# A change to a kernel

A Trainium2 kernel in Tile. Each change is traced through the code before it is run; then its result is given, and at the end why.

## The inputs

From the reference program:

~~~python
D_MODEL = 1024
BATCH = 1
SEQ = 512
DEPTH = 1
SC_WIDTH = D_MODEL // 4
SC_GROUPS = 4
SC_KERNEL = 3
SB_HEAD_DIM = 64
SB_HEADS = (D_MODEL // 4) // SB_HEAD_DIM
SB_WIDTH = SB_HEADS * SB_HEAD_DIM
SB_BLOCK = 128
SSM_INNER = D_MODEL // 2
SSM_HEAD_DIM = 64
SSM_HEADS = SSM_INNER // SSM_HEAD_DIM
SSM_GROUPS = 2
SSM_STATE = 64
SSM_CONV = 4
SSM_CHUNK = 256
SSM_CONV_DIM = SSM_INNER + 2 * SSM_GROUPS * SSM_STATE
N_BRANCH = 3
FFN_HIDDEN = -(-8 * D_MODEL // (3 * 256)) * 256
NORM_EPS = 1e-6
N_MOD = 6
PROJ_SIZES = (SC_WIDTH, SC_WIDTH, SC_WIDTH,
              SB_WIDTH, SB_WIDTH, SB_WIDTH,
              SSM_INNER, SSM_CONV_DIM, SSM_HEADS,
              D_MODEL, D_MODEL, D_MODEL)
IN_PROJ = sum(PROJ_SIZES)
kernel_name = "hybrid_shortconv_stickbreak_ssd_block"
_drawn_inputs = setup_inputs
def setup_inputs(seed: int = 0) -> dict:
    key = jax.random.key(seed)
    ks = jax.random.split(key, 24)
    f32 = jnp.float32
    def nrm(k, shape, fan_in):
        return jax.random.normal(k, shape, f32) * (fan_in ** -0.5)
    def gain(k, shape):
        return 1.0 + 0.05 * jax.random.normal(k, shape, f32)
    dt0 = jnp.exp(jax.random.uniform(ks[14], (DEPTH, SSM_HEADS), f32,
                                     jnp.log(1e-3), jnp.log(1e-1)))
    return {
        "x": jax.random.normal(ks[0], (BATCH, SEQ, D_MODEL), f32),
        "c": jax.random.normal(ks[1], (BATCH, D_MODEL), f32),
        "mod_w": nrm(ks[2], (DEPTH, D_MODEL, N_MOD * D_MODEL), D_MODEL),
        "mod_b": 0.02 * jax.random.normal(ks[3], (DEPTH, N_MOD * D_MODEL), f32),
        "g_pre_mix": gain(ks[4], (DEPTH, D_MODEL)),
        "g_post_mix": gain(ks[5], (DEPTH, D_MODEL)),
        "g_pre_ffn": gain(ks[6], (DEPTH, D_MODEL)),
        "g_post_ffn": gain(ks[7], (DEPTH, D_MODEL)),
        "w_in": nrm(ks[8], (DEPTH, D_MODEL, IN_PROJ), D_MODEL),
        "sc_conv_w": nrm(ks[9], (DEPTH, SC_KERNEL, SC_WIDTH), SC_KERNEL),
        "ssm_conv_w": nrm(ks[10], (DEPTH, SSM_CONV, SSM_CONV_DIM), SSM_CONV),
        "ssm_conv_b": 0.02 * jax.random.normal(ks[11], (DEPTH, SSM_CONV_DIM), f32),
        "ssm_dt_bias": dt0 + jnp.log(-jnp.expm1(-dt0)),
        "ssm_a_log": jnp.log(jax.random.uniform(ks[12], (DEPTH, SSM_HEADS), f32, 1.0, 16.0)),
        "ssm_d": 1.0 + 0.1 * jax.random.normal(ks[13], (DEPTH, SSM_HEADS), f32),
        "ssm_norm_w": gain(ks[15], (DEPTH, SSM_INNER)),
        "w_sc_out": nrm(ks[16], (DEPTH, SC_WIDTH, D_MODEL), SC_WIDTH),
        "w_sb_out": nrm(ks[17], (DEPTH, SB_WIDTH, D_MODEL), SB_WIDTH),
        "w_ssm_out": nrm(ks[18], (DEPTH, SSM_INNER, D_MODEL), SSM_INNER),
        "w_o": nrm(ks[19], (DEPTH, D_MODEL, D_MODEL), D_MODEL),
        "w_ffn_in": nrm(ks[20], (DEPTH, D_MODEL, 2 * FFN_HIDDEN), D_MODEL),
        "w_ffn_out": nrm(ks[21], (DEPTH, FFN_HIDDEN, D_MODEL), FFN_HIDDEN),
    }
def setup_inputs(seed=0):
    import zlib
    import numpy as np
    out = dict(_drawn_inputs(seed))
    spreads = {}
    factors = {'ssm_conv_b': 8.0, 'ssm_d': 8.0, 'ssm_norm_w': 5.535}
    for name, (base, spread) in spreads.items():
        noise = np.random.default_rng([zlib.crc32(name.encode()), seed]).standard_normal(out[name].shape)
        drawn = base * np.exp(spread * noise) if base else spread * noise
        out[name] = __import__('jax').numpy.asarray(drawn.astype(out[name].dtype))
    for name, factor in factors.items():
        out[name] = (out[name] * factor).astype(out[name].dtype)
    return out
~~~

## The kernel

This version passes the check below. Parts that the changes do not touch are left out, as marked.

~~~python
from contextlib import ExitStack
import concourse.bass as bass
import concourse.tile as tile
from concourse import mybir
from concourse._compat import with_exitstack
F32 = mybir.dt.float32
FR = mybir.dt.float32r
AF = mybir.ActivationFunctionType
ALU = mybir.AluOpType
PSUM = bass.MemoryType.PSUM
P = 128
T = 512
NTB = T // P
D = 1024
KD = D // P
FFN = 2816
MF = FFN // P
EPS = 1e-6
NT2 = 39
LOOK = 3
LATE = 3
DBG = None
C_SCB, C_SCC, C_SCX = 0, 256, 512
C_Q, C_K, C_V = 768, 1024, 1280
C_Z, C_XBC, C_DT = 1536, 2048, 2816
C_GATE = (2824, 3848, 4872)
@with_exitstack
def hybrid_block(ctx: ExitStack, tc, x, c, mod_w, mod_b, g_pre_mix, g_post_mix, g_pre_ffn,
                 g_post_ffn, w_in, sc_conv_w, ssm_conv_w, ssm_conv_b, ssm_dt_bias, ssm_a_log,
                 ssm_d, ssm_norm_w, w_sc_out, w_sb_out, w_ssm_out, w_o, w_ffn_in, w_ffn_out,
                 out):
    nc = tc.nc
    vec, act, pool, pe = nc.vector, nc.scalar, nc.gpsimd, nc.tensor
    x, out = x[0], out[0]
    mod_w, mod_b, w_in = mod_w[0], mod_b[0], w_in[0]
    w_o, w_ffn_in, w_ffn_out = w_o[0], w_ffn_in[0], w_ffn_out[0]
    w_sc_out, w_sb_out, w_ssm_out = w_sc_out[0], w_sb_out[0], w_ssm_out[0]
    cp = ctx.enter_context(tc.tile_pool(name="cp", bufs=1))
    wp = ctx.enter_context(tc.tile_pool(name="wp", bufs=4))
    sm = ctx.enter_context(tc.tile_pool(name="sm", bufs=2))
    gp = ctx.enter_context(tc.tile_pool(name="gp", bufs=1))
    ps = ctx.enter_context(tc.tile_pool(name="ps", bufs=8, space=PSUM))
    def bank(name):
        return ps.tile([P, 512], F32, tag="bank", name=name)
    def dbg(name, ap):
        if DBG is not None:
            DBG(nc, name, ap)
    def half(hf):
        return slice(hf * 512, hf * 512 + 512)
    def blk(tb):
        return slice(tb * P, (tb + 1) * P)
    act.preload_act_table_set("natural_log_exp_and_others")
    hh = gp.tile([P, KD, T], FR, tag="h_hi", name="hh")
    hl = gp.tile([P, KD, T], FR, tag="h_lo", name="hl")
    ma = ExitStack()
    tp = ma.enter_context(tc.tile_pool(name="tp", bufs=1))
    def t2(name, dt=F32):
        return tp.tile([P, 512], dt, tag="t2", name=name, bufs=NT2)
    c8 = cp.tile([P, KD], F32, name="c8")
    nc.scalar.dma_start(c8, c[0].rearrange("(p r) -> p r", r=KD))
    def raw_tile():
        return wp.tile([P, 2048], F32, tag="wraw", name="wraw", bufs=3)
    def load_start(k):
        mwt = raw_tile().rearrange("p (r j n) -> p r j n", r=KD, j=2)
        for j in range(2):
            nc.sync.dma_start(
                mwt[:, :, j, :],
                mod_w[:, j * D + k * P:j * D + (k + 1) * P].rearrange("(p r) n -> p r n", r=KD))
        return mwt
    mws = {0: load_start(0)}
    xn = [[t2("xn") for _ in range(2)] for _ in range(NTB)]
    for tb in range(NTB):
        for hf in range(2):
            nc.sync.dma_start(xn[tb][hf], x[blk(tb), half(hf)])
    rows = cp.tile([P, P], F32, name="rows")
    R_GMIX, R_MODB, R_SC, R_SSM, R_CB, R_NW = 0, 8, 32, 38, 62, 68
    early = ((R_GMIX, g_pre_mix), (R_MODB, mod_b[0:2 * D].unsqueeze(0)))
    late = ((R_SC, sc_conv_w[0]), (R_SSM, ssm_conv_w[0]), (R_CB, ssm_conv_b),
            (R_NW, ssm_norm_w))
    def load_rows(eng, parts):
        for r0, src in parts:
            s2 = src.rearrange("a (r q) -> (a r) q", q=P)
            r0 = r0 + 32 if r0 >= 32 else r0
            eng.dma_start(rows[r0:r0 + s2.shape[0], :], s2)
    load_rows(nc.scalar, early)
    eps_c = cp.tile([P, 1], F32, name="eps_c")
    pool.memset(eps_c, EPS)
    one_c = cp.tile([P, 1], F32, name="one_c")
    pool.memset(one_c, 1.0)
    ident = cp.tile([P, P], F32, name="ident")
    pool.memset(ident, 0.0)
    pool.affine_select(out=ident, in_=ident, compare_op=ALU.not_equal, fill=1.0, base=0,
                       pattern=[[-1, P]], channel_multiplier=1)
    ones = cp.tile([P, P], F32, name="ones")
    pool.memset(ones, 1.0)
    onesr = cp.tile([P, P], FR, name="onesr")
    pool.memset(onesr.bitcast(F32), 1.0)
    load_rows(nc.gpsimd, late)
    dtb = cp.tile([P, 8], F32, name="dtb")
    nc.gpsimd.dma_start(dtb, ssm_dt_bias[0].partition_broadcast(P))
    aneg = cp.tile([P, 8], F32, name="aneg")
    nc.gpsimd.dma_start(aneg, ssm_a_log[0].partition_broadcast(P))
    dsk = cp.tile([P, 8], F32, name="dsk")
    nc.gpsimd.dma_start(dsk, ssm_d[0].partition_broadcast(P))
    sc8 = cp.tile([P, KD], F32, name="sc8")
    act.activation(sc8, c8, AF.Exp, scale=-1.0)
    vec.tensor_scalar(sc8, sc8, 1.0, None, op0=ALU.add)
    vec.reciprocal(sc8, sc8)
    vec.tensor_tensor(sc8, sc8, c8, ALU.mult)
    def rstd_from(dst, ssum, n):
        act.activation(dst, ssum, AF.Ln, scale=1.0 / n, bias=eps_c)
        act.activation(dst, dst, AF.Exp, scale=-0.5)
    def split(hi, lo, src):
        act.copy(hi, src)
        vec.tensor_tensor(lo, src, hi.bitcast(F32), ALU.subtract)
    def mm3(o, whi, wlo, xhi, xlo, start, stop):
        pe.matmul(o, whi, xhi, start=start, stop=False)
        pe.matmul(o, whi, xlo, start=False, stop=False)
        pe.matmul(o, wlo, xhi, start=False, stop=stop)
    def sigm(dst, src):
        act.activation(dst, src, AF.Exp, scale=-1.0)
        act.activation(dst, dst, AF.Ln, bias=one_c)
        act.activation(dst, dst, AF.Exp, scale=-1.0)
    chunks, pieces, raws = [], [], []
    at = {"dma": 0, "split": 0, "use": 0, "raw": 0}
    def w_cols(src, c0, n=256):
        chunks.append(("cols", [[(0, KD, src[:, c0:c0 + n])]], n, n // P))
    def w_rows(src, k0, nk, fs, ncol):
        chunks.append(("rows", [[(0, nk, src[k0 * P:(k0 + nk) * P, fs])]], ncol,
                       nk * ncol // 1024))
    def load_chunk():
# ... lines 132 to 141 left out
        if kind == "mod":
            raws.append(got[0])
        for j in range(npc):
            for raw in got:
                pieces.append((kind, raw, ncol, j))
    def split_piece():
        while at["split"] >= len(pieces):
            load_chunk()
        kind, raw, ncol, j = pieces[at["split"]]
        n = {"cols": P, "v": 264, "rows": ncol}[kind]
        nk = {"cols": KD, "v": 2, "rows": 1024 // n}[kind]
        hi = wp.tile([P, 1024], FR, tag="whi", name="whi")[:, 0:nk * n]
        lo = wp.tile([P, 1024], FR, tag="wlo", name="wlo")[:, 0:nk * n]
# ... lines 155 to 157 left out
        if kind == "cols":
            split(hi, lo, raw[:, :, blk(j)])
        else:
            split(hi[:, :, 0:ncol], lo[:, :, 0:ncol], raw[:, ks, :])
        if kind == "v":
            split(hi[:, :, 256:264], lo[:, :, 256:264], wdr[:, ks, :])
        pieces[at["split"]] = (hi, lo)
        at["split"] += 1
    def piece():
        i = at["use"]
        at["use"] += 1
        while at["split"] < min(i + LOOK, n_pieces):
            split_piece()
        return pieces[i]
    def mod_chunk():
        i = at["raw"]
        at["raw"] += 1
        while len(raws) <= i:
            load_chunk()
        return raws[i]
    def mod_acc(acc, mw):
        vec.tensor_scalar(acc, mw[:, 0], sc8[:, 0:1], None, op0=ALU.mult)
        for r in range(1, KD):
            vec.scalar_tensor_tensor(acc, mw[:, r], sc8[:, r:r + 1], acc, op0=ALU.mult,
                                     op1=ALU.add)
    pv = bank("pv")
    pe.transpose(pv[:, 0:24], rows[0:24, :], ident[0:24, 0:24])
    V = cp.tile([P, 72], F32, name="V")
    vec.tensor_copy(V[:, 0:24], pv[:, 0:24])
    b1p = cp.tile([P, KD], F32, name="b1p")
    vec.tensor_scalar(b1p, V[:, R_MODB + 8:R_MODB + 16], 1.0, None, op0=ALU.add)
    def start_mod(k):
        mwt = mws.pop(k)
        acc = t2("smacc").rearrange("p (a n) -> p a n", a=2)
        mw2 = mwt.rearrange("p r j n -> p r (j n)")
        for r in range(KD):
            if r < 2:
                vec.tensor_scalar(acc[:, r, :], mw2[:, r], sc8[:, r:r + 1], None, op0=ALU.mult)
            else:
                vec.scalar_tensor_tensor(acc[:, r % 2, :], mw2[:, r], sc8[:, r:r + 1],
                                         acc[:, r % 2, :], op0=ALU.mult, op1=ALU.add)
        out_ = sm.tile([P, 256], F32, tag="macc", name="macc")
        vec.tensor_tensor(out_, acc[:, 0, :], acc[:, 1, :], ALU.add)
        return out_
    accs = {0: start_mod(0)}
    ss = sm.tile([P, NTB, 2], F32, name="ss1", bufs=1)
    rs = sm.tile([P, NTB], F32, name="rs1", bufs=1)
    for tb in range(NTB):
        for hf in range(2):
            sq = t2("sqx")
            act.activation(sq, xn[tb][hf], AF.Square, accum_out=ss[:, tb, hf:hf + 1])
        vec.tensor_tensor(rs[:, tb:tb + 1], ss[:, tb, 0:1], ss[:, tb, 1:2], ALU.add)
        rstd_from(rs[:, tb:tb + 1], rs[:, tb:tb + 1], D)
        vec.tensor_scalar(xn[tb][0], xn[tb][0], rs[:, tb:tb + 1], None, op0=ALU.mult)
    NX = 5
    XM = (4, 5, 0, 1, 2)
    px = {m: bank(f"xbc{m}") for m in XM}
    def start_h(k):
        pm = bank("pm")
        for j in range(2):
            pe.matmul(pm[:, j:j + 1], accs[k][:, blk(j)], ones[:, 0:1], start=True, stop=True)
        col = sm.tile([P, 2], F32, tag="mcol", name="mcol")
        vec.tensor_scalar(col[:, 0:1], pm[:, 0:1], V[:, R_MODB + k:R_MODB + k + 1], None,
                          op0=ALU.add)
        vec.tensor_scalar(col[:, 1:2], pm[:, 1:2], b1p[:, k:k + 1],
                          V[:, R_GMIX + k:R_GMIX + k + 1], op0=ALU.add, op1=ALU.mult)
        pt = bank("pt")
        for tb in range(NTB):
            pe.transpose(pt[:, blk(tb)], xn[tb][k // 4][:, blk(k % 4)], ident)
        h32 = t2("h32")
        act.activation(hh[:, k, :], pt, AF.Identity, scale=col[:, 1:2], bias=col[:, 0:1])
        act.activation(h32, pt, AF.Identity, scale=col[:, 1:2], bias=col[:, 0:1])
        vec.tensor_tensor(hl[:, k, :], h32, hh[:, k, :].bitcast(F32), ALU.subtract)
    def start_w(k):
        wr = tp.tile([P, NX * P], F32, tag="wxr", name="wxr", bufs=2)
        nc.sync.dma_start(wr[:, 0:2 * P], w_in[blk(k), C_XBC + 512:C_XBC + 768])
        nc.sync.dma_start(wr[:, 2 * P:], w_in[blk(k), C_XBC:C_XBC + (NX - 2) * P])
        wh = wp.tile([P, NX * P], FR, tag="whi", name="wxh")
        wl = wp.tile([P, NX * P], FR, tag="wlo", name="wxl")
        act.copy(wh, wr)
        pool.tensor_tensor(wl, wr, wh.bitcast(F32), ALU.subtract)
        return wh, wl
    ws = {0: start_w(0)}
    start_h(0)
    for k in range(KD):
        if k + 1 < KD:
            mws[k + 1] = load_start(k + 1)
            ws[k + 1] = start_w(k + 1)
            accs[k + 1] = start_mod(k + 1)
            if k == 1:
                for tb in range(NTB):
                    vec.tensor_scalar(xn[tb][1], xn[tb][1], rs[:, tb:tb + 1], None, op0=ALU.mult)
        wh, wl = ws.pop(k)
        def mms(i):
            mm3(px[XM[i]], wh[:, blk(i)], wl[:, blk(i)], hh[:, k, :], hl[:, k, :], k == 0,
                k == KD - 1)
        for i in range(NX):
            mms(i)
            if i == 2 and k + 1 < KD:
                start_h(k + 1)
    dbg("hh", hh.bitcast(F32))
    pv = bank("pv2")
    pe.transpose(pv[:, 32:72], rows[64:104, :], ident[64:104, 64:104])
    vec.tensor_copy(V[:, 32:72], pv[:, 32:72])
    ut = tp.tile([P, P], F32, name="ut")
    pool.affine_select(out=ut, in_=ones, compare_op=ALU.is_ge, fill=0.0, base=0,
                       pattern=[[1, P]], channel_multiplier=-1)
    negones = tp.tile([P, P], FR, name="negones")
    pool.memset(negones.bitcast(F32), -1.0)
    tmpt = t2("tmpt")
    pool.affine_select(out=tmpt[:, 0:P], in_=negones.bitcast(F32), compare_op=ALU.is_ge, fill=0.0,
                       base=0, pattern=[[-1, P]], channel_multiplier=1)
    negtri = tp.tile([P, P], FR, name="negtri")
    vec.tensor_copy(negtri, tmpt[:, 0:P])
    sel = tp.tile([40, 8, P], FR, name="sel")
    for q in range(2):
        s_ = t2("sel32")
        s4 = s_[0:40].rearrange("p (h t) -> p h t", h=4)
        pool.memset(s4, 0.0)
        for b in (0, -32):
            pool.affine_select(out=s4, in_=s4, compare_op=ALU.not_equal, fill=1.0,
                               base=b - 4 * q, pattern=[[-1, 4], [0, P]], channel_multiplier=1)
        vec.tensor_copy(sel[:, 4 * q:4 * q + 4, :], s4)
    act.activation(aneg, aneg, AF.Exp)
    vec.tensor_scalar(aneg, aneg, -1.0, None, op0=ALU.mult)
    dcol = cp.tile([P, 4], F32, name="dcol")
    d2 = dsk.rearrange("p (m e) -> p m e", e=2)
    vec.tensor_copy(dcol[0:64, :], d2[0:64, :, 0])
    vec.tensor_copy(dcol[64:128, :], d2[64:128, :, 1])
    x16 = gp.tile([P, 8, T], F32, tag="x16", name="xs")
    xs = [x16[:, m, :] for m in range(6)]
    vt = [x16[:, 6 + m, :] for m in range(2)]
    def ssm_conv(m, src):
        xp = tp.tile([P, T + 3], F32, tag="xp", name="xp", bufs=2)
        pool.memset(xp[:, 0:3], 0.0)
        act.copy(xp[:, 3:], src)
        cv = t2("cv")
        def wcol(k):
            return V[:, R_SSM + 6 * k + m:R_SSM + 6 * k + m + 1]
        vec.tensor_scalar(cv, xp[:, 3:], wcol(3), V[:, R_CB + m:R_CB + m + 1], op0=ALU.mult,
                          op1=ALU.add)
        for k in (2, 1, 0):
            vec.scalar_tensor_tensor(cv, xp[:, k:k + T], wcol(k), cv, op0=ALU.mult, op1=ALU.add)
        sigm(xs[m], cv)
        pool.tensor_tensor(xs[m], cv, xs[m], ALU.mult)
        dbg(f"xs{m}", xs[m])
    for m in XM:
        ssm_conv(m, px[m])
    def cm_tile(pt, w):
        for k in range(KD):
            mm3(pt, w[0][:, k, :], w[1][:, k, :], hh[:, k, :], hl[:, k, :], k == 0, k == KD - 1)
    def w_mod(part, q4):
        n0 = part * D + q4 * 256
        chunks.append(("mod", [[(0, KD, mod_w[:, n0:n0 + 256])]], 256, 0))
    def w_proj(mp):
        cs = slice(mp * 256, (mp + 1) * 256)
        chunks.append(("cols", [[(0, 2, w_sc_out[:, cs]), (2, 2, w_sb_out[:, cs]),
                                 (4, 4, w_ssm_out[:, cs])]], 256, 2))
    mods = [(p_, q4) for p_ in (2, 3, 4) for q4 in range(4)]
    MODS_AT = (1, 1, 2)
    w_cols(w_in, C_XBC + 384, P)
    chunks.append(("v", [[(0, KD, w_in[:, C_V:C_V + 256])]], 256, 4))
    for c0 in (C_Q, C_K, C_SCC, C_SCX, C_SCB, C_Z, C_Z + 256):
        w_cols(w_in, c0)
    for b in range(3):
        w_cols(w_in, C_GATE[b])
    nm = 0
    for mp in range(4):
        for b in range(3):
            if mp < 3:
                for _ in range(MODS_AT[b]):
                    w_mod(*mods[nm])
                    nm += 1
                w_cols(w_in, C_GATE[b] + (mp + 1) * 256)
        w_proj(mp)
    for _ in range(2):
        for kp in range(4):
            w_rows(w_o, 2 * kp, 2, slice(0, D), D)
    for mp in range(MF // 2):
        chunks.append(("cols", [[(0, KD, w_ffn_in[:, o + mp * 256:o + (mp + 1) * 256])]
                                for o in (0, FFN)], 256, 2))
    for hf in range(2):
        for k0 in range(0, MF, 4):
            w_rows(w_ffn_out, k0, min(4, MF - k0), half(hf), 512)
            if hf == 0 and k0 // 4 < 4:
                w_mod(5, k0 // 4)
    n_pieces = sum(ch[3] * len(ch[1]) for ch in chunks)
    dt = cp.tile([P, NTB, 8], F32, name="dt")
    wdr = cp.tile([P, KD, 8], F32, name="wdr")
    nc.gpsimd.dma_start(wdr, w_in[:, C_DT:C_DT + 8].rearrange("(k p) n -> p k n", p=P))
    px3 = bank("xbc3")
    cm_tile(px3, piece())
    pvts = [bank("pvt") for _ in range(NTB)]
    for k in range(KD):
        if k % 2 == 0:
            vh, vl = piece()
        for tb in range(NTB):
            mm3(pvts[tb][:, 0:264], hh[:, k, blk(tb)], hl[:, k, blk(tb)], vh[:, k % 2, :],
                vl[:, k % 2, :], k == 0, k == KD - 1)
    ssm_conv(3, px3)
    for tb in range(NTB):
        vec.tensor_tensor(dt[:, tb, :], pvts[tb][:, 256:264], dtb, ALU.add)
        act.copy(vt[tb // 2][:, (tb % 2) * 256:(tb % 2) * 256 + 256], pvts[tb][:, 0:256])
    def vblk(tb, h):
        return vt[tb // 2][:, (tb % 2) * 256 + h * 64:(tb % 2) * 256 + h * 64 + 64]
    def small(name):
        return sm.tile([P, NTB, 8], F32, tag="dts", name=name, bufs=4)
# ... lines 365 to 367 left out
    r_ = small("r_")
    vec.tensor_scalar(r_, e_, 2.0, None, op0=ALU.add)
    vec.reciprocal(r_, r_)
    vec.tensor_tensor(r_, r_, e_, ALU.mult)
    r2 = small("r2")
    vec.tensor_tensor(r2, r_, r_, ALU.mult)
    pl = small("pl")
    vec.tensor_scalar(pl, r2, 1.0 / 17.0, None, op0=ALU.mult)
    for n in (15, 13, 11, 9, 7, 5, 3):
        vec.scalar_tensor_tensor(pl, pl, 1.0 / n, r2, op0=ALU.add, op1=ALU.mult)
    vec.scalar_tensor_tensor(pl, pl, 1.0, r_, op0=ALU.add, op1=ALU.mult)
    vec.tensor_scalar(dt, dt, 0.0, None, op0=ALU.max)
    vec.scalar_tensor_tensor(dt, pl, 2.0, dt, op0=ALU.mult, op1=ALU.add)
    dbg("dt", dt)
    av = cp.tile([P, NTB, 8], F32, name="av")
    vec.tensor_tensor(av, dt, aneg.unsqueeze(1).to_broadcast([P, NTB, 8]), ALU.mult)
    qT = [t2("qT") for _ in range(2)]
    kz = [t2("kz") for _ in range(4)]
    for h in range(4):
        o = 64 - (h % 2) * 64
        pool.memset(kz[h][o:o + 64, :], 0.0)
    for m in range(2):
        pq = bank("pq")
# ... lines 391 to 399 left out
    def causal(t_):
        t4 = t_.rearrange("p (h t) -> p h t", h=4)
        pool.affine_select(out=t4, in_=t4, compare_op=ALU.is_gt, fill=0.0, base=0,
                           pattern=[[0, 4], [1, P]], channel_multiplier=-1)
# ... lines 404 to 470 left out
    def v8(t):
        return t.rearrange("p (h d) -> p h d", h=8)
    ys, zs = [], []
    yc16 = gp.tile([P, 8, T], FR, tag="x16", name="yc")
    ych = [yc16[:, m, :] for m in range(4)]
    ycl = [yc16[:, 4 + m, :] for m in range(4)]
    def ssd():
# ... lines 478 to 481 left out
        acs = cp.tile([P, 5, 8], F32, name="acs")
        tot = sm.tile([P, NTB, 8], F32, name="tot", bufs=1)
        vec.tensor_copy(tot, pa[:, 32:64].rearrange("p (a n) -> p a n", a=4))
        vec.tensor_copy(acs[:, 0:4, :], pa[:, 0:32].rearrange("p (a n) -> p a n", a=4))
        for tb in (1, 3):
# ... lines 487 to 489 left out
        for tb in range(NTB):
# ... lines 491 to 500 left out
        for tb in range(2):
            pe.transpose(ptb[:, tb * P:(tb + 1) * P], xs[4][:, tb * P:(tb + 1) * P], ident)
        btok = tp.tile([P, 2, P], F32, name="btok", bufs=1)
        act.copy(btok, ptb[:, 0:256].rearrange("p (a n) -> p a n", a=2))
        pr = bank("pr")
        for tb in range(NTB):
# ... lines 507 to 511 left out
        wend = sm.tile([P, 2, 8], F32, name="wend")
# ... lines 513 to 516 left out
        for tb in range(2):
# ... lines 518 to 574 left out
        def apply(h, py, decs, ce):
# ... lines 576 to 583 left out
            pe.matmul(py[rsl, 256:512], prev[:, h, :], ce[:, 0:256], start=False, stop=True,
                      skip_group_check=True)
            if h % 2:
                m = h // 2
                y = t2("ys")
                vec.scalar_tensor_tensor(y, xs[m], dcol[:, m:m + 1], py, op0=ALU.mult,
                                         op1=ALU.add)
                ys.append(y)
                dbg(f"ys{m}", y)
        queue, py = [], None
        for h in range(8):
            queue.append((h, decays(h)))
            yield
            if len(queue) > 1:
                h0, d = queue.pop(0)
                if h0 % 2 == 0:
                    py = bank("py")
                apply(h0, py, *d)
        apply(7, py, *queue.pop(0)[1])
        yield
        while len(zs) < 4:
            yield
        for g in range(2):
            sqs = []
            for j in range(2):
                m = 2 * g + j
                vec.tensor_tensor(ys[m], ys[m], zs[m], ALU.mult)
                sq = t2("sqy")
                act.activation(sq, ys[m], AF.Square)
                sh, sl = t2("sqh", FR), t2("sql", FR)
                split(sh, sl, sq)
                sqs += [sh, sl]
            yield
            pg = bank("pg")
            for j in range(4):
                pe.matmul(pg, onesr, sqs[j], start=(j == 0), stop=(j == 3))
            rg = t2("rg")
            rstd_from(rg, pg, 256)
            for j in range(2):
                m = 2 * g + j
                vec.scalar_tensor_tensor(ys[m], ys[m], V[:, R_NW + m:R_NW + m + 1], rg,
                                         op0=ALU.mult, op1=ALU.mult)
                split(ych[m], ycl[m], ys[m])
                dbg(f"yc{m}", ys[m])
        yield
    sides = []
    def pump():
        for g in list(sides):
            if next(g, "end") == "end":
                sides.remove(g)
    sides += [attention(), ssd()]
    yah = [t2("yah", FR) for _ in range(2)]
    yal = [t2("yal", FR) for _ in range(2)]
    cvs = []
    for m in range(2):
        p1 = bank("pscc")
        cm_tile(p1, piece())
        cc = t2("cc")
        act.copy(cc, p1)
        cvs.append(cc)
        pump()
    for m in range(2):
        p2 = bank("pscx")
        cm_tile(p2, piece())
        up = tp.tile([P, T + 3], F32, tag="xp", name="up", bufs=2)
        pool.memset(up[:, 0:2], 0.0)
        vec.tensor_tensor(up[:, 2:T + 2], p2, cvs[m], ALU.mult)
        cv = cvs[m]
        def wcol(k):
            return V[:, R_SC + 2 * k + m:R_SC + 2 * k + m + 1]
        vec.tensor_scalar(cv, up[:, 2:T + 2], wcol(2), None, op0=ALU.mult)
        for k in (1, 0):
            vec.scalar_tensor_tensor(cv, up[:, k:k + T], wcol(k), cv, op0=ALU.mult, op1=ALU.add)
        pump()
    for m in range(2):
        p3 = bank("pscb")
        cm_tile(p3, piece())
        vec.tensor_tensor(cvs[m], p3, cvs[m], ALU.mult)
        split(yah[m], yal[m], cvs[m])
        dbg(f"ya{m}", cvs[m])
        pump()
    for m in range(4):
        pz = bank("pzz")
# ... lines 667 to 669 left out
        vec.tensor_tensor(sg, sg, pz, ALU.mult)
        zs.append(sg)
        pump()
    def gate():
        pgt = bank("pgt")
        cm_tile(pgt, piece())
        gt = t2("gate")
        sigm(gt, pgt)
        pump()
        return gt
    gts = [gate() for _ in range(6)]
    while sides:
        pump()
    G1, SH, SC = ([t2(n) for _ in range(2)] for n in ("G1", "SH", "SC"))
    rows_of = {2: (G1, g_post_mix, 0.0), 3: (SH, None, 0.0), 4: (SC, g_pre_ffn, 1.0)}
    def mod_step(part, q4):
        dsts, gain, plus = rows_of[part]
        n0 = part * D + q4 * 256
        if gain is not None and q4 % 2 == 0:
            nc.gpsimd.dma_start(dsts[q4 // 2],
                                gain[0, q4 * 256:q4 * 256 + 512].partition_broadcast(P))
        dst = dsts[q4 // 2][:, (q4 % 2) * 256:(q4 % 2) * 256 + 256]
        brow = sm.tile([1, 256], F32, tag="brow", name="brow", bufs=2)
        nc.gpsimd.dma_start(brow, mod_b[n0:n0 + 256].unsqueeze(0))
        acc = sm.tile([P, 256], F32, tag="macc", name="macc2")
        mod_acc(acc, mod_chunk())
        vec.tensor_tensor(acc[0:1, :], acc[0:1, :], brow, ALU.add)
        ah = sm.tile([P, 256], FR, tag="mah", name="mah", bufs=1)
        al = sm.tile([P, 256], FR, tag="mal", name="mal", bufs=1)
        split(ah, al, acc)
        yield
        pm = bank("pmr")
        pe.matmul(pm[:, 0:256], onesr, ah, start=True, stop=False)
        pe.matmul(pm[:, 0:256], onesr, al, start=False, stop=True)
        if gain is None:
            act.copy(dst, pm[:, 0:256])
        else:
            vec.scalar_tensor_tensor(dst, pm[:, 0:256], plus, dst, op0=ALU.add, op1=ALU.mult)
    def mods_in_turn(steps):
        for st_ in steps:
            yield from mod_step(*st_)
            yield
    mh, ml = [], []
    nm = 0
    for mp in range(4):
        nxt = []
        for b in range(3):
            if mp < 3:
                n = MODS_AT[b]
                sides.append(mods_in_turn(mods[nm:nm + n]))
                nm += n
                nxt += [gate(), gate()]
                while sides:
                    pump()
        for j in range(2):
            m = 2 * mp + j
            hi, lo = piece()
            acc = None
            for b, (k0, nk, bh, bl) in enumerate(((0, 2, yah, yal), (2, 2, ybh, ybl),
                                                  (4, 4, ych, ycl))):
                pb = bank("pbr")
                for k in range(nk):
                    mm3(pb, hi[:, k0 + k, :], lo[:, k0 + k, :], bh[k], bl[k], k == 0,
                        k == nk - 1)
                gt = gts[2 * b + j]
                vec.tensor_tensor(gt, gt, pb, ALU.mult)
                if b:
                    vec.tensor_tensor(gt, gt, acc, ALU.add)
                acc = gt
            mh.append(t2("mh", FR))
            ml.append(t2("ml", FR))
            split(mh[m], ml[m], acc)
            dbg(f"mg{m}", acc)
        gts = nxt
    h2h = gp.tile([P, KD, T], FR, tag="h_hi", name="h2h")
    h2l = gp.tile([P, KD, T], FR, tag="h_lo", name="h2l")
    x1 = gp.tile([P, NTB, D], F32, tag="x16", name="x1")
    for tb in range(NTB):
        nc.gpsimd.dma_start(x1[:, tb, :], x[blk(tb), :])
    def wo_mm(pos, tb, w, k):
        for hf in range(2):
            mm3(pos[hf], mh[k][:, blk(tb)], ml[k][:, blk(tb)], w[0][:, 0, half(hf)],
                w[1][:, 0, half(hf)], k == 0, k == KD - 1)
    def x1_chain(tb, pos):
        st = sm.tile([P, 6], F32, tag="st", name="st", bufs=4)
        for hf in range(2):
            sq = t2("sq2")
            act.activation(sq, pos[hf], AF.Square, accum_out=st[:, hf:hf + 1])
        vec.tensor_tensor(st[:, 0:1], st[:, 0:1], st[:, 1:2], ALU.add)
        rstd_from(st[:, 2:3], st[:, 0:1], D)
        xms = []
        for hf in range(2):
            t_ = t2("t2k")
            xv = x1[:, tb, half(hf)]
            vec.scalar_tensor_tensor(t_, pos[hf], st[:, 2:3], G1[hf], op0=ALU.mult,
                                     op1=ALU.mult)
            vec.tensor_tensor(xv, xv, t_, ALU.add)
            act.activation(t_, xv, AF.Square, accum_out=st[:, 3 + hf:4 + hf])
            xm = t2("xm")
            pool.tensor_tensor(xm, xv, SC[hf], ALU.mult)
            xms.append(xm)
        vec.tensor_tensor(st[:, 3:4], st[:, 3:4], st[:, 4:5], ALU.add)
        rstd_from(st[:, 5:6], st[:, 3:4], D)
        for hf in range(2):
            vec.scalar_tensor_tensor(xms[hf], xms[hf], st[:, 5:6], SH[hf], op0=ALU.mult,
                                     op1=ALU.add)
        return xms
    def h2_tiles(tb, xms):
        for q in range(2):
            pt = bank("pt2")
            for j in range(4):
                pe.transpose(pt[:, blk(j)], xms[q][:, blk(j)], ident)
            p3 = pt.rearrange("p (k t) -> p k t", k=4)
            dst = slice(4 * q, 4 * q + 4)
            act.copy(h2h[:, dst, blk(tb)], p3)
            vec.tensor_tensor(h2l[:, dst, blk(tb)], p3, h2h[:, dst, blk(tb)].bitcast(F32),
                              ALU.subtract)
    todo = []
    for tp2 in range(2):
        tbs = (2 * tp2, 2 * tp2 + 1)
        pos = {tb: [bank("pwo") for _ in range(2)] for tb in tbs}
        ws = {}
# ... lines 792 to 797 left out
        for k in range(KD - LATE, KD):
            ws[k] = piece()
        for tb in tbs:
            for k in range(KD - LATE, KD):
                wo_mm(pos[tb], tb, ws[k], k)
            todo.append((tb, x1_chain(tb, pos[tb])))
    def ffn_mm(pt, w, ts, first, last):
        for k in range(KD):
            mm3(pt[:, ts], w[0][:, k, :], w[1][:, k, :], h2h[:, k, ts], h2l[:, k, ts], k == 0,
                k == KD - 1)
# ... lines 808 to 810 left out
    for i in range(4):
        pf[i], fw[i] = bank("pf"), piece()
        ffn_mm(pf[i], fw[i], lo_t, True, False)
        if i == 1:
            h2_tiles(*todo.pop(0))
    h2_tiles(*todo.pop(0))
    dbg("x1", x1)
    ma.close()
    fp = ctx.enter_context(tc.tile_pool(name="fp", bufs=1))
    fq = ctx.enter_context(tc.tile_pool(name="fq", bufs=2))
    fh = fp.tile([P, MF, T], FR, name="fh")
    fl = fp.tile([P, MF, T], FR, name="fl")
    for i in range(4):
        ffn_mm(pf[i], fw[i], hi_t, False, True)
    for m in range(MF):
        if m < 2:
            pg, pu = pf[2 * m], pf[2 * m + 1]
        else:
            pg, pu = bank("pfg"), bank("pfu")
            for pt in (pg, pu):
                ffn_mm(pt, piece(), all_t, True, True)
        f = fq.tile([P, T], F32, tag="f", name="f")
        sigm(f, pg)
        vec.tensor_tensor(f, f, pg, ALU.mult)
        vec.tensor_tensor(f, f, pu, ALU.mult)
        split(fh[:, m, :], fl[:, m, :], f)
    so = sm.tile([P, NTB, 4], F32, name="so", bufs=1)
    y0 = gp.tile([P, NTB, 512], F32, tag="h_hi", name="y0")
    tt = gp.tile([P, 8, 512], F32, tag="h_lo", name="tt")
    G2 = [tt[:, 0, :], tt[:, 1, :]]
    rows_of[5] = (G2, g_post_ffn, 0.0)
    def fo_mm(o, tb, w, k0):
        for k in range(2):
            mm3(o, fh[:, k0 + k, blk(tb)], fl[:, k0 + k, blk(tb)], w[0][:, k, :], w[1][:, k, :],
                k0 + k == 0, k0 + k == MF - 1)
    NPF = MF // 2
    for hf in range(2):
        acc = [bank(f"pfo{tb}") for tb in range(NTB)]
        ws = {}
        for i in range(NPF - LATE):
            w = piece()
            for tb in range(NTB):
                fo_mm(acc[tb], tb, w, 2 * i)
            if hf == 0:
                if i == 0:
                    sides.append(mods_in_turn([(5, q4) for q4 in range(4)]))
                pump()
        for i in range(NPF - LATE, NPF):
            ws[i] = piece()
        for tb in range(NTB):
            for i in range(NPF - LATE, NPF):
                fo_mm(acc[tb], tb, ws[i], 2 * i)
            act.activation(tt[:, 2 + tb, :], acc[tb], AF.Square, accum_out=so[:, tb, hf:hf + 1])
            if hf == 0:
                vec.tensor_tensor(y0[:, tb, :], acc[tb], G2[0], ALU.mult)
                continue
            xa, xb = x1[:, tb, 0:512], x1[:, tb, 512:1024]
            y1 = tt[:, 6 + tb % 2, :]
            vec.tensor_tensor(y1, acc[tb], G2[1], ALU.mult)
            vec.tensor_tensor(so[:, tb, 2:3], so[:, tb, 0:1], so[:, tb, 1:2], ALU.add)
            rstd_from(so[:, tb, 3:4], so[:, tb, 2:3], D)
            vec.scalar_tensor_tensor(xa, y0[:, tb, :], so[:, tb, 3:4], xa, op0=ALU.mult,
                                     op1=ALU.add)
            nc.sync.dma_start(out[blk(tb), 0:512], xa)
            vec.scalar_tensor_tensor(xb, y1, so[:, tb, 3:4], xb, op0=ALU.mult, op1=ALU.add)
            nc.scalar.dma_start(out[blk(tb), 512:1024], xb)
_INS = ['x', 'c', 'mod_w', 'mod_b', 'g_pre_mix', 'g_post_mix', 'g_pre_ffn', 'g_post_ffn', 'w_in',
        'sc_conv_w', 'ssm_conv_w', 'ssm_conv_b', 'ssm_dt_bias', 'ssm_a_log', 'ssm_d',
        'ssm_norm_w', 'w_sc_out', 'w_sb_out', 'w_ssm_out', 'w_o', 'w_ffn_in', 'w_ffn_out']
_OUTS = [((1, 512, 1024), 'float32')]
def kernel(**inputs):
    import numpy as _np
    import concourse.bacc as _bacc
    from concourse.bass_utils import run_bass_kernel_spmd as _run
    nc = _bacc.Bacc("TRN2", target_bir_lowering=False, num_devices=1)
    arrays, args = {}, []
    for name in _INS:
        a = _np.ascontiguousarray(inputs[name])
        arrays[f"in_{name}_dram"] = a
        args.append(nc.dram_tensor(f"in_{name}_dram", a.shape, mybir.dt.from_np(a.dtype),
                                   kind="ExternalInput").ap())
    for i, (shape, dtype) in enumerate(_OUTS):
        args.append(nc.dram_tensor(f"out_{i}_dram", shape, mybir.dt.from_np(_np.dtype(dtype)),
# ... lines 894 to 896 left out
    r = _run(nc, [arrays], core_ids=[0])
    return r.results[0]["out_0_dram"]
~~~

## The check

Each version is built for the chip and then run in the instruction-level simulator with its race detector on. The run must end, and the outputs must be finite and agree with the reference within bounds. A version can fail by a data race, a semaphore race, a deadlock, NaN or inf, wrong values, a read of memory that it has not written, or a refusal by the build. The simulator fills memory that was never written with NaN and refuses most reads of bytes that still belong to an earlier tile. Tile gives a tile its slot at its first write; tiles of one tag take their slots in the order in which the code first writes them, while other ready work may be reordered; a deadlock over slots is found when the kernel is built.

## Change 1, to the kernel above

~~~diff
--- before.py
+++ after.py
@@ -68,8 +68,18 @@
                 mod_w[:, j * D + k * P:j * D + (k + 1) * P].rearrange("(p r) n -> p r n", r=KD))
         return mwt
     mws = {0: load_start(0)}
+    NX = 5
+    XM = (4, 5, 0, 1, 2)
+    def load_wx(k):
+        wr = tp.tile([P, NX * P], F32, tag="wxr", name="wxr", bufs=2)
+        nc.sync.dma_start(wr[:, 0:2 * P], w_in[blk(k), C_XBC + 512:C_XBC + 768])
+        nc.sync.dma_start(wr[:, 2 * P:], w_in[blk(k), C_XBC:C_XBC + (NX - 2) * P])
+        return wr
+    wrs = {}
     xn = [[t2("xn") for _ in range(2)] for _ in range(NTB)]
     for tb in range(NTB):
+        if tb == NTB - 1:
+            wrs[0] = load_wx(0)
         for hf in range(2):
             nc.sync.dma_start(xn[tb][hf], x[blk(tb), half(hf)])
     rows = cp.tile([P, P], F32, name="rows")
@@ -199,18 +209,30 @@
         out_ = sm.tile([P, 256], F32, tag="macc", name="macc")
         vec.tensor_tensor(out_, acc[:, 0, :], acc[:, 1, :], ALU.add)
         return out_
+    def start_w(k):
+        wr = wrs.pop(k)
+        wh = wp.tile([P, NX * P], FR, tag="whi", name="wxh")
+        wl = wp.tile([P, NX * P], FR, tag="wlo", name="wxl")
+        act.copy(wh, wr)
+        pool.tensor_tensor(wl, wr, wh.bitcast(F32), ALU.subtract)
+        return wh, wl
     accs = {0: start_mod(0)}
     ss = sm.tile([P, NTB, 2], F32, name="ss1", bufs=1)
     rs = sm.tile([P, NTB], F32, name="rs1", bufs=1)
+    ws = {}
     for tb in range(NTB):
+        if tb == NTB - 1:
+            ws[0] = start_w(0)
         for hf in range(2):
             sq = t2("sqx")
-            act.activation(sq, xn[tb][hf], AF.Square, accum_out=ss[:, tb, hf:hf + 1])
+            if hf == 0 or tb < NTB - 1:
+                act.activation(sq, xn[tb][hf], AF.Square, accum_out=ss[:, tb, hf:hf + 1])
+            else:
+                vec.scalar_tensor_tensor(sq, xn[tb][hf], 1.0, xn[tb][hf], op0=ALU.mult,
+                                         op1=ALU.mult, accum_out=ss[:, tb, hf:hf + 1])
         vec.tensor_tensor(rs[:, tb:tb + 1], ss[:, tb, 0:1], ss[:, tb, 1:2], ALU.add)
         rstd_from(rs[:, tb:tb + 1], rs[:, tb:tb + 1], D)
         vec.tensor_scalar(xn[tb][0], xn[tb][0], rs[:, tb:tb + 1], None, op0=ALU.mult)
-    NX = 5
-    XM = (4, 5, 0, 1, 2)
     px = {m: bank(f"xbc{m}") for m in XM}
     def start_h(k):
         pm = bank("pm")
@@ -228,33 +250,27 @@
         act.activation(hh[:, k, :], pt, AF.Identity, scale=col[:, 1:2], bias=col[:, 0:1])
         act.activation(h32, pt, AF.Identity, scale=col[:, 1:2], bias=col[:, 0:1])
         vec.tensor_tensor(hl[:, k, :], h32, hh[:, k, :].bitcast(F32), ALU.subtract)
-    def start_w(k):
-        wr = tp.tile([P, NX * P], F32, tag="wxr", name="wxr", bufs=2)
-        nc.sync.dma_start(wr[:, 0:2 * P], w_in[blk(k), C_XBC + 512:C_XBC + 768])
-        nc.sync.dma_start(wr[:, 2 * P:], w_in[blk(k), C_XBC:C_XBC + (NX - 2) * P])
-        wh = wp.tile([P, NX * P], FR, tag="whi", name="wxh")
-        wl = wp.tile([P, NX * P], FR, tag="wlo", name="wxl")
-        act.copy(wh, wr)
-        pool.tensor_tensor(wl, wr, wh.bitcast(F32), ALU.subtract)
-        return wh, wl
-    ws = {0: start_w(0)}
     start_h(0)
+    mws[1] = load_start(1)
+    accs[1] = start_mod(1)
     for k in range(KD):
         if k + 1 < KD:
-            mws[k + 1] = load_start(k + 1)
+            wrs[k + 1] = load_wx(k + 1)
             ws[k + 1] = start_w(k + 1)
-            accs[k + 1] = start_mod(k + 1)
-            if k == 1:
-                for tb in range(NTB):
-                    vec.tensor_scalar(xn[tb][1], xn[tb][1], rs[:, tb:tb + 1], None, op0=ALU.mult)
+        if k + 2 < KD:
+            mws[k + 2] = load_start(k + 2)
         wh, wl = ws.pop(k)
-        def mms(i):
+        for i in range(NX):
             mm3(px[XM[i]], wh[:, blk(i)], wl[:, blk(i)], hh[:, k, :], hl[:, k, :], k == 0,
                 k == KD - 1)
-        for i in range(NX):
-            mms(i)
-            if i == 2 and k + 1 < KD:
+            if i == 1 and k + 1 < KD:
+                if k == 2:
+                    for tb in range(NTB):
+                        vec.tensor_scalar(xn[tb][1], xn[tb][1], rs[:, tb:tb + 1], None,
+                                          op0=ALU.mult)
                 start_h(k + 1)
+                if k + 2 < KD:
+                    accs[k + 2] = start_mod(k + 2)
     dbg("hh", hh.bitcast(F32))
     pv = bank("pv2")
     pe.transpose(pv[:, 32:72], rows[64:104, :], ident[64:104, 64:104])
@@ -323,12 +339,12 @@
         w_cols(w_in, C_GATE[b])
     nm = 0
     for mp in range(4):
-        for b in range(3):
+        for j in range(3):
             if mp < 3:
-                for _ in range(MODS_AT[b]):
-                    w_mod(*mods[nm])
-                    nm += 1
-                w_cols(w_in, C_GATE[b] + (mp + 1) * 256)
+                w_cols(w_in, C_GATE[j] + (mp + 1) * 256)
+            if nm < len(mods):
+                w_mod(*mods[nm])
+                nm += 1
         w_proj(mp)
     for _ in range(2):
         for kp in range(4):
@@ -641,7 +657,7 @@
         cc = t2("cc")
         act.copy(cc, p1)
         cvs.append(cc)
-        pump()
+    pump()
     for m in range(2):
         p2 = bank("pscx")
         cm_tile(p2, piece())
@@ -698,6 +714,7 @@
         al = sm.tile([P, 256], FR, tag="mal", name="mal", bufs=1)
         split(ah, al, acc)
         yield
+        yield
         pm = bank("pmr")
         pe.matmul(pm[:, 0:256], onesr, ah, start=True, stop=False)
         pe.matmul(pm[:, 0:256], onesr, al, start=False, stop=True)
@@ -710,17 +727,11 @@
             yield from mod_step(*st_)
             yield
     mh, ml = [], []
-    nm = 0
+    sides.append(mods_in_turn(mods))
     for mp in range(4):
         nxt = []
-        for b in range(3):
-            if mp < 3:
-                n = MODS_AT[b]
-                sides.append(mods_in_turn(mods[nm:nm + n]))
-                nm += n
-                nxt += [gate(), gate()]
-                while sides:
-                    pump()
+        if mp < 3:
+            nxt = [gate() for _ in range(6)]
         for j in range(2):
             m = 2 * mp + j
             hi, lo = piece()
~~~

### Trace

**Step 1, hunks in order.**
- Prologue: `NX`, `XM`, `load_wx` move up. `wrs[0]` (tag `wxr`, 2 slots, [128,640]) is loaded before the last `xn` pair.
- `start_w` splits a preloaded `wr` (tags `whi`/`wlo`, 4 slots). `ws[0]` is made before the last squares, and the last one goes to VectorE with `accum_out`.
- K loop: modulation sums run two ahead (`wraw` 3 slots, `macc` 2). `start_h` moves to i == 1 and the `xn[tb][1]` scaling to k == 2.
- Chunk list: one `w_mod` after each gate chunk, three per `mp`, `mp` = 3 included.
- One `pump()` leaves the `pscc` loop.
- `mod_step` gains a second `yield`.
- A single `mods_in_turn(mods)` replaces the groups. `while sides: pump()` is gone from the `mp` loop.

**Step 2, the early x projection weights.** `load_wx(0)` writes columns 0:256 and 256:640 of `wr`, all 640. `start_w(0)` pops it after that, and each `wrs[k + 1]` is written on the line before its `start_w`. With two `wxr` slots, tile 2 waits for the copy and subtract of tile 0, neither of which needs tile 2. Closed.

**Step 3, the square on VectorE.** Both inputs are the same F32 SBUF tile, so they start in one quadrant. The product of (x·1.0) and x goes to `sq`, and its sum to `ss[:, 3, 1:2]`. The add that follows reads exactly that column. Tile places the wait on the accumulator output. The operands are legal and the value is the sum of squares.

**Step 4, the modulation pipeline for h.** Before the loop, accs 0 and 1 exist. At k = 0, `mws[2]` loads, `start_h(1)` reads `accs[1]`, then `start_mod(2)` takes the slot of acc 0, whose matmuls were in `start_h(0)`. At k = 3, `start_h(4)` reads `accs[4]`, made at k = 2. At k = 6, `start_h(7)` reads `accs[7]`, made at k = 5. Raw tiles k + 1 and k + 2 fit three slots.

Does any transpose read an unscaled second half? `start_h(4)` at k = 3 is the first to use `xn[tb][1]`, and the scaling is written at k = 2. Closed.

**Step 5, the removed pump before `pscx`.** `attention()` and `ssd()` advance one turn less there, but `while sides: pump()` after the six first gates still drains both. `ssd` waits for `len(zs) < 4` by yielding, and four `zs` are appended before that drain. Their unseen bodies prevent a full count of `t2` slots; nothing printed shows a fault.

**Step 6, how many pumps the twelve modulation steps get.** One step now costs three turns: DMA, `mod_acc` and `split`; an empty turn; then the `pmr` matmuls, after which `mods_in_turn` yields. Step s starts on turn 3s + 1, so the twelfth ends on turn 36. Where are the turns? `gate()` pumps once, and `if mp < 3: nxt = [gate() for _ in range(6)]` gives 6 × 3 = 18. The `for j in range(2)` body calls `piece`, `mm3`, `vec` and `split`, with no `pump`. At the loop's end steps 0 to 5 are done: part 2 whole, part 3 quarters 0 and 1. `SH[1]` and both `SC` tiles have no writer yet.

**Step 7, who consumes them.** `x1_chain` does `pool.tensor_tensor(xm, xv, SC[hf], ALU.mult)` and adds `SH[hf]`. Lines 792 to 797 are left out. The printed code resumes pumping only at `fo_mm` with hf == 0, after `ma.close()`. That gives `NPF - LATE` = 8 turns, when part 5's generator is also in `sides`. So an `SC` read precedes its first write in the code.

**Step 8, the `wraw` slots.** Chunks arrive as gate, mod, gate, mod, gate, mod, proj; for `mp` = 3 they are mod, mod, mod, proj. Consumption is two steps per `mp`:
- After `mp` = 0, steps 0 and 1 are consumed and raw 2 is left.
- After `mp` = 1, steps 2 and 3 are consumed; raws 4 and 5 are left.
- After `mp` = 2, steps 4 and 5 are consumed; raws 6, 7 and 8 are left. These fill all three slots as proj 2 and then raws 9, 10 and 11 ask for one.

**Step 9, can reordering free them?** The readers of raws 6 onward are written in the ffn output phase. `mod_acc` needs only `sc8`, its raw and a `macc` slot, so VectorE work could be hoisted. Acc 6 is split into `mah`/`mal` (one slot each), releasing its `macc` slot. The next two accs fill both `macc` slots, so raws 6, 7 and 8 could be released.

The next split needs `mah`, which is held until the `pmr` matmul of step 6. That bank has tag `bank` and is first written after every `pbr`, `pwo`, `pf` and `pfo` bank ahead of it in code order. Raws 9, 10 and 11 therefore keep all three `wraw` slots.

**Step 10, closing the cycle.** Proj 3 needs a `wraw` slot. The `mp` = 3 `pbr` matmuls need proj 3. The late `pmr` bank comes after those banks. `mah` is freed only by that `pmr`, `macc` only by `mah`, and raw 9 only by `macc`. Without hoisting, the ring already closes at proj 2. Interleaving with part 5's generator changes which step takes which raw, not the count: six readers (raws 6 to 11), all in that late phase.

**Step 11, weighing.** Two faults share one root, 18 turns where 36 are needed. The slot cycle does not depend on schedule and appears as the build places proj 2 or proj 3, ahead of the `x1_chain` code. The unwritten `SC` read is the rival, should the build reject it while tracing. The mis-paired raws in the ffn phase would come later. The forecast is a build that finds a deadlock over `wraw` slots.

Verdict before the run: it deadlocks (chance of passing: 4 in 100).

### Result

The version deadlocked.

~~~text
DeadlockException: Deadlock detected!
Tile x1_3282 (needed by I-3283, InstDMACopy from kernel.py::759) is waiting for a slot of tag 'x16' of pool 'gp' (bufs=1); all of that tag's slots are held by yc_1031.
Tile mah_5392 (needed by I-5394, InstTensorCopy from kernel.py::124) is waiting for a slot of tag 'mah' (without tag= or offset=, a tile's tag is its name) of pool 'sm' (bufs=1); all of that tag's slots are held by mah_5375.
Tile macc2_5510 (needed by I-5511, InstTensorScalarPtr from kernel.py::189) is waiting for a slot of tag 'macc' of pool 'sm' (bufs=2); all of that tag's slots are held by macc2_5382, macc2_5494.
Tile brow_5642 (needed by I-5643, InstDMACopy from kernel.py::709) is waiting for a slot of tag 'brow' (without tag= or offset=, a tile's tag is its name) of pool 'sm' (bufs=2); all of that tag's slots are held by brow_5508, brow_5625.
Tile wraw_3114 (needed by I-3115, InstDMACopy from kernel.py::150) is waiting for a slot of tag 'wraw' (without tag= or offset=, a tile's tag is its name) of pool 'wp' (bufs=3); all of that tag's slots are held by wraw_3108, wraw_3110, wraw_3112.
If the tiles on a line above must be live at the same time, raise bufs= for their tag or give some of them another tag.
  line 906, in kernel: with tile.TileContext(nc) as tc:
~~~

## Trying a fix

Steps 6, 9 and 10: 18 turns against 36 leave raws 9 to 11 as wraw_3108, wraw_3110 and wraw_3112, blocking proj 3 (wraw_3114). mah_5375 and both macc2 tiles close the late chain. Part 5 repeats the slip: its four steps need 12 turns, but get 8.

~~~diff
--- before.py
+++ after.py
@@ -748,4 +748,5 @@
                     vec.tensor_tensor(gt, gt, acc, ALU.add)
                 acc = gt
+                pump()
             mh.append(t2("mh", FR))
             ml.append(t2("ml", FR))
@@ -867,4 +868,6 @@
                     sides.append(mods_in_turn([(5, q4) for q4 in range(4)]))
                 pump()
+        while sides:
+            pump()
         for i in range(NPF - LATE, NPF):
             ws[i] = piece()
~~~

Each of the first three `mp` passes now has 6 + 6 turns, so turn 36 ends step 11 before proj 3 is used; turn 37 retires the generator. Raw 11 is read on turn 34, and recounted unread raws never exceed three. Part 5 reads its last raw on turn 10, in the new drain. The risks are the `t2` count, near 39 while `SC` and `mh` grow, and faults the deadlock hid. Chance of passing: 87 in 100.

The patched version passed the check.

The pass confirms that the pumps after `acc = gt` end the slot cycle. The part 5 drain was not tested alone, so its need rests on the count of 12 turns against 8. The patched version was not run on a chip. The patch cures the fault for the check and undoes no line. It gives up the spacing of part 5's last turns, which the drain writes back to back. The nearness of `t2` to 39 rests partly on left-out lines.

## Why change 1 failed

The deciding rule: tiles of one tag are first written in code order, as stated with the check, and a slot is free only after its tile's readers. A reader written late can be hoisted only as far as its own slots allow, and the `pmr` banks hold that chain behind the `pbr` banks. Before the change, `while sides: pump()` ended every group inside the `mp` loop, so each chunk had its reader, and each row its write, ahead of the projection.

In part 5 the rule is one of coverage. With two turns a step, four steps fitted the 8 pumps exactly. The second `yield` makes that 12, and `hf` = 1 has no pump, so without a drain only step 2's gain DMA, on turn 7, would write `G2[1]`. Its two quarters would never be multiplied by their modulation, which gives wrong values rather than a read of unwritten memory.

On a chip. The build stops while the instructions are being ordered, so no program exists and nothing reaches a chip.

The trace in hindsight. Steps 6, 8, 9 and 10 decided it, and they hold. The result settles step 9's doubt about hoisting: the waiter is likely proj 3 rather than proj 2, since the four `wraw` ids run two apart and only `mp` = 3 lists three mods and a proj in a row.

Step 7's second fault, `SC` read before any write in code order, was not reported. In the patched version the `SC` rows are written by turn 36, ahead of `x1_chain`. Step 7 also printed the 8 turns of the output phase, but did not set them against part 5's own 12. Step 5 left `t2` slots open on left-out lines; no `t2` tile appears in the message, and the patched version passed.

To carry over. When a side generator gains yields or its drain loop is removed, count turns needed against the pumps before its results are used, at every place that runs it, and check that each preloaded chunk's reader can run without waiting for anything that needs a later load into that slot.
